# A change to a kernel

A Trainium2 kernel in raw Bass. Each change is traced through the code before it is run; then its result is given, and at the end why.

## The inputs

From the reference program:

~~~python
D_MODEL = 1024
BATCH = 1
SEQ = 256
DEPTH = 1
SB_HEADS = 8
SB_HEAD_DIM = 64
MLA_HEADS = 8
QK_NOPE_DIM = 64
QK_ROPE_DIM = 32
V_HEAD_DIM = 64
Q_LORA_RANK = 256
KV_LORA_RANK = 128
SB_WIDTH = SB_HEADS * SB_HEAD_DIM
MLA_WIDTH = MLA_HEADS * V_HEAD_DIM
D_MIX = SB_WIDTH + MLA_WIDTH
IN_COLS = 3 * SB_WIDTH + Q_LORA_RANK + KV_LORA_RANK + QK_ROPE_DIM
D_FF = 2816
CONV_WIDTH = 3
PLE_DIM = 256
Q_BLOCK = 128
ROPE_THETA = 10000.0
NORM_EPS = 1e-6
MAX_POS_OFFSET = 4096
CHUNK = 64
D_MIX_2 = D_MODEL
C_CONV = D_MIX_2 // 4
CONV_WIDTH_2 = 31
N_HEADS = 8
HEAD_DIM = 64
D_ATT = N_HEADS * HEAD_DIM
D_Q_LAT = 256
D_KV_LAT = 128
IDX_HEADS = 8
IDX_DIM = 64
TOPK_MAX = 256
C_POOL = D_MIX_2 // 4
POOL_WINDOWS = (2, 4, 8, 16)
POOL_GROUP = C_POOL // 4
N_GROUPS = 4
EXPERTS_PER_GROUP = 8
N_EXPERTS = N_GROUPS * EXPERTS_PER_GROUP
D_EXPERT = 512
MOE_BLOCK = 128
EPS = 1e-6
IN_SPLITS = (C_CONV, C_CONV, D_Q_LAT, D_KV_LAT, IDX_HEADS * IDX_DIM, IDX_DIM, IDX_HEADS, C_POOL)
def setup_inputs(seed=0):
    out = dict(first_inputs(seed))
    for name, value in second_inputs(seed + 1).items():
        if name != "x":
            out[name + "_2"] = value
    return out
def setup_inputs(seed=0):
    import zlib
    import numpy as np
    out = dict(_drawn_inputs(seed))
    spreads = {}
    factors = {'conv_b': 6.183,
     'g_ple_gate': 5.526,
     'b_ple_gate': 8.0,
     'norm1_g_2': 8.0,
     'conv_b_2': 52.749,
     'conv_ln_g_2': 8.0,
     'conv_ln_b_2': 50.986,
     'q_norm_g_2': 8.0,
     'kv_norm_g_2': 8.0,
     'w_uq_2': 3.159,
     'w_uk_2': 3.061,
     'pool_scale_2': 5.623,
     'norm2_g_2': 5.33,
     'router_g_b_2': 8.0,
     'router_e_b_2': 8.0}
    for name, (base, spread) in spreads.items():
        noise = np.random.default_rng([zlib.crc32(name.encode()), seed]).standard_normal(out[name].shape)
        drawn = base * np.exp(spread * noise) if base else spread * noise
        out[name] = __import__('jax').numpy.asarray(drawn.astype(out[name].dtype))
    for name, factor in factors.items():
        out[name] = (out[name] * factor).astype(out[name].dtype)
    return out
~~~

## The kernel

This version passes the check below. Parts that the changes do not touch are left out, as marked.

~~~python
import math
import itertools
import concourse.bass as bass
from concourse import mybir
from contextlib import ExitStack
import numpy as np
F32 = mybir.dt.float32
F32R = mybir.dt.float32r
I32 = mybir.dt.int32
ALU = mybir.AluOpType
ACT = mybir.ActivationFunctionType
AX = mybir.AxisListType
S = 256
NE = 32
GROUPS = NE // 4
RING = 7
SLOT = 4096
# ... lines 18 to 42 left out
STREAM = ([("win", 1), ("win", 3), ("win", 2), ("wqkv", 0)] + [("modw", j) for j in range(4, 10)] + [("wo", 0), ("wo", 1)]
# ... lines 44 to 47 left out
PLACE = dict(zip(STREAM, itertools.chain((1, 2, 3, 4, 5), itertools.cycle((0, 1, 2, 3, 6, 4, 5)))))
BEFORE = {x: y for i, x in enumerate(STREAM) for y in [z for z in STREAM[:i] if PLACE[z] == PLACE[x]][-1:]}
# ... lines 50 to 60 left out
    def then_inc(self, signal, *key):
        signal.value += signal.step
        signal.at[key[0] if len(key) == 1 else key] = signal.value
        if self.ins is not None:
            self.ins.then_inc(signal.sem, signal.step)
        return (signal.sem, signal.value)
class Program:
# ... lines 68 to 70 left out
    def wait_ge(self, *marks):
        for mark in marks:
            if mark is None:
                continue
            sem, value = mark
            if value > self.passed.get(id(sem), 0):
                self.passed[id(sem)] = value
                if self.e is not None:
                    self.e.wait_ge(sem, value)
    def matmul(self, o, l, r, start, stop):
        return Issue(self.e and self.e.matmul(o, l, r, start=start, stop=stop, skip_group_check=True))
# ... lines 82 to 107 left out
    def reduce(self, o, i, op):
        return Issue(self.e and self.e.tensor_reduce(o, i, AX.X, op))
# ... lines 110 to 112 left out
    def products_sum(self, o, a, b, total):
        return Issue(self.e and self.e.tensor_tensor_reduce(out=o, in0=a, in1=b, scale=1.0, scalar=0.0, op0=ALU.mult, op1=ALU.add,
                                                            accum_out=total))
    def dma_start(self, o, i):
        return Issue(self.e and self.e.dma_start(o, i))
def build(nc, A, out):
    with ExitStack() as ctx:
# ... lines 120 to 126 left out
        ring = sb("ring", [128, RING * SLOT])
# ... lines 128 to 132 left out
        sq = sb("sq", [128, 2048])
# ... lines 134 to 143 left out
        ps = ctx.enter_context(nc.psum_tensor("ps", [128, 8, 512], F32))
        made = {}
        def signals(name):
            made[name] = tuple(Signal(sem(f"{e}_{name}")) for e in ("pe", "act", "dve", "pool"))
# ... lines 148 to 154 left out
        pe_joint, act_joint, dve_joint, pool_joint = signals("joint")
        pe_up, act_up, dve_up, pool_up = signals("up")
        pe_down, act_down, dve_down, pool_down = signals("down")
        pe_gate, act_gate, dve_gate, pool_gate = signals("gate")
        pe_in2, act_in2, dve_in2, pool_in2 = signals("in2")
        pe_conv, act_conv, dve_conv, pool_conv = signals("conv")
        pe_out2, act_out2, dve_out2, pool_out2 = signals("out2")
        pe_route, act_route, dve_route, pool_route = signals("route")
        pe_exp, act_exp, dve_exp, pool_exp = signals("exp")
        pe_end, act_end, dve_end, pool_end = signals("end")
# ... lines 165 to 171 stand in the diff
        over_stored = Signal(sem("over_stored"), 16)
        def slot(name, j):
            i = PLACE[name, j]
            return ring[:, i * SLOT:(i + 1) * SLOT]
        def loaded(name, j, half=0):
            return ring_in[PLACE[name, j]][name, j, half]
# ... lines 178 to 185 left out
        def bank(b, lo=0, hi=512):
            return ps[:, b, lo:hi]
# ... lines 188 to 199 left out
        ident, ntri, ones = cn("ident"), cn("ntri"), cn("ones")
# ... lines 201 to 289 left out
        lg = ar[:, 0:72].rearrange("p (j n) -> p j n", n=36)
# ... lines 291 to 319 left out
        more.update({7 + i: [ar[:, 4096 + SLOT * i:4096 + SLOT * (i + 1)]] for i in range(3)})
        more.update({17: more[8], 18: more[9]})
        part8, whole = misc[:, 16:32], misc[:, 32:38]
        END = GROUPS - 1
# ... lines 324 to 328 left out
        def expert(j, lo, n):
            if j not in more:
                return slot("exps", j)[:, lo:lo + n]
            at = 0
            for m in more[j]:
                if at <= lo and lo + n <= at + m.shape[1]:
                    return m[:, lo - at:lo - at + n]
                at += m.shape[1]
        def expert_in(j):
# ... lines 338 to 355 stand in the diff
                for k, (x, ready) in enumerate(squares):
                    q = 32 * (k % 4)
# ... lines 358 to 363 stand in the diff
                return t
            def mod_half(j, kk, *free):
                mod_slot(j, *free, parts=(kk,))
            def mod_slot(j, *free, parts=(0, 1)):
                b = 4 if j > 7 else 5
                pe.wait_ge(loaded("modw", j), pool_mod["cond", j // 10], *free)
                for kk in parts:
# ... lines 371 to 377 left out
            def mod_total(s, *free):
                pe.wait_ge(dve_mod["sum", s], *free)
                for c in range(4):
                    t = pe.matmul(ps[:, 5, 4 * c:4 * c + 4], ar[:, modp + 128 * c:modp + 128 * c + 128], ident[:, 0:128:32], True, True)
                t.then_inc(pe_mod, "total", s)
# ... lines 383 to 388 left out
            for k in range(8):
                pe.wait_ge(landed[("w0", "w1", "w2", "w2", "w4", "w4", "w6", "w6")[k]]["all"], dve_in["h", k])
# ... lines 391 to 394 left out
            pe.wait_ge(landed["con"]["all"])
            column_sums(0, [(tile(sq, k), act_in["sq", k // 4]) for k in range(8)]).then_inc(pe_in, "sums")
            for k in range(8):
                _, wh, wl = part("k", k)
# ... lines 399 to 407 left out
                if k == 0:
                    pe.wait_ge(act_in["sums"])
                    pe.matmul(half(0, 1), ones, sd[:, 0, :], True, True).then_inc(pe_in, "total")
# ... lines 411 to 445 left out
            for k in range(8):
                _, wh, wl = part("lat", k)
# ... lines 448 to 459 left out
            for k in range(8):
                _, wh, wl = part("v", k)
# ... lines 462 to 486 left out
            for i in range(4):
                b = (4, 5, OB[1], OB[0])[i]
                pe.wait_ge(loaded("wqkv", 0), *((act_lat["root", 0], act_lat["root", 1]), (), (act_lat["v", 0],), (act_stick["o", 0],))[i])
# ... lines 490 to 548 left out
            pe.matmul(half(7, 1), ones, sd[:, 0, :], True, True).then_inc(pe_wo, "total", 0)
# ... lines 550 to 559 left out
            def out_products(j, n, ks):
                o = bank(2 * j + n)
                for k in ks:
                    _, wh, wl = wo_part(n, k)
# ... lines 564 to 571 left out
            for n in range(2):
                for j in range(2):
                    out_products(j, n, range(4))
                    if (j, n) == (0, 0):
# ... lines 576 to 578 left out
                        pe.matmul(half(5, 1), ones, sd[:, 1, :], True, True).then_inc(pe_wo, "total", 1)
# ... lines 580 to 591 left out
            def token_sums(name, b, *free):
                pe.wait_ge(*free)
                column_sums(b, [(tile(sq, k), act_joint[name, "xsq", k // 2]) for k in range(8)]).then_inc(pe_joint, name, "sums")
            def token_columns(name, b):
                pe.wait_ge(act_joint[name, "sums"])
# ... lines 597 to 628 left out
            def down(f, j, n):
# ... lines 630 to 633 left out
                if f == 0:
                    pe.wait_ge(act_joint["mix", "rroot"], dve_up["h", 7], dve_joint["mix", "x", 3])
# ... lines 636 to 647 left out
            def embed(j, n, *free):
                pe.wait_ge(loaded("wple", 0), landed["p"]["all"], *free)
# ... lines 650 to 653 left out
            def gate(j, n, k):
                _, wh, wl = gate_part(n, k)
                xh, xl = (fr[:, o + S * k + 128 * j:o + S * k + 128 * j + 128] for o in GX)
                o = bank(ZB[j, n])
                pe.wait_ge((pool_gate if ("lo", n, k) in POOL_GATE else dve_gate)["lo", n, k], dve_gate["x_lo", k])
# ... lines 659 to 663 left out
            to_features("ffn", (0, 1, 2, 3))
            embed(1, 0, dve_joint["ffn", "mt", 1, 0])
            embed(0, 1, act_gate["e", 0, 0])
            embed(1, 1, act_gate["e", 1, 0])
            mod_half(10, 0, dve_up["conv", 9, 1])
            pe.wait_ge(act_gate["e", 1, 1], dve_joint["ffn", "mt", 1, 1])
            for k in range(8):
                for j in range(2):
                    gate(j, 0, k)
                if k == 4:
                    token_sums("ffn", 3, dve_joint["ffn", "x", 7])
                    token_columns("ffn", 3)
# ... lines 676 to 691 stand in the diff
                return three_products(o, wh[:, c], wl[:, c], tile(fr, k, HH), tile(fr, k, HL), (0, 2, 1)[p], start, k == 7 and p == 2)
            for k in range(8):
                pe.wait_ge(act_in2["hi", 0, k], act_in2["hh", k])
                for p in range(3):
# ... lines 696 to 700 left out
            mod_total(2, act_gate["e", 0, 1])
# ... lines 702 to 705 left out
            for j in range(2):
                pe.wait_ge((act_joint["ple", "rroot"], dve_in2["h", 7])[j])
# ... lines 708 to 720 left out
            pe.wait_ge(loaded("win2", 2), act_in2["h", 7])
# ... lines 722 to 743 left out
            for j in range(2):
                pe.wait_ge(loaded("win2", 3))
# ... lines 746 to 760 left out
            for j in range(2):
                b = 4 if j == 0 else 6
                pe.wait_ge(loaded("wsm2", 0), act_conv["ckv"], dve_conv["ckv"] if j else None)
# ... lines 764 to 803 left out
            pe.wait_ge(loaded("wout2", 0), act_conv["mix", 1], act_conv["qa", 2])
# ... lines 805 to 825 left out
            pe.wait_ge(loaded("wout2", 1))
# ... lines 827 to 850 left out
            def token_major(n):
                for c in range(4):
                    k = 4 * (n % 2) + c
                    t = pe.transpose(ps[:, TOKB[n], 128 * c:128 * c + 128], xT[:, k * S + 128 * (n // 2):k * S + 128 * (n // 2) + 128], ident)
                t.then_inc(pe_route, "tokens", n)
            def over_tokens(i):
                for c in range(4):
# ... lines 858 to 860 left out
                    pe.matmul(bank(YB[i], 128 * c, 128 * c + 128), xT[:, k * S + 128 * (i // 2):k * S + 128 * (i // 2) + 128], ident,
# ... lines 862 to 865 left out
            for j in range(2):
                t = pe.matmul(ps[:, ST, S + j:S + j + 1], sums[:, 128 * j:128 * j + 128], ones[:, 0:1], True, True)
            t.then_inc(pe_route, "cols")
            for n in (2, 1, 3):
# ... lines 870 to 875 stand in the diff
            def gather(g, n):
                b = 2 + n
                pe.wait_ge(dve_exp["chosen", g, 1], dve_exp["y", g - 1 if n or g == 1 else g - 2, n], act_exp["row", 1, 0] if g == 4 and n == 0 else None)
                for c in range(4):
# ... lines 880 to 884 left out
            def first_gather(p):
                for k in (2 * p, 2 * p + 1):
                    b, c = (1, 128 * (k % 2)) if p == 2 else (2 + k % 2, 0)
                    for j in range(2):
# ... lines 889 to 891 left out
                        if k == 1:
                            pe.wait_ge(act_route["h", 1])
                        if p == 2:
                            pe.wait_ge(dve_route["mxc"], dve_exp["x", 0, 4] if k % 2 else None)
# ... lines 896 to 901 stand in the diff
            pe.matmul(ps[:, rk, 64:96], ones, M[:, 1, :], False, True).then_inc(pe_route, "count")
            def spread_row(i, c, free):
                for n in range(2):
                    pe.wait_ge(*free[n])
                    for k in range(4 * n, 4 * n + 4):
                        t = pe.matmul(bank(2 + n, 128 * (k % 4), 128 * (k % 4) + 128), c[:, k:k + 1].broadcast_to([128, 128]), ident,
# ... lines 908 to 913 left out
            for g in range(GROUPS):
                x0 = 1024 * (g % 2)
                for m in range(2):
                    for s in range(4):
# ... lines 918 to 922 left out
                        for kk in range(2):
# ... lines 924 to 927 left out
                            if k == 0 and g == 0 and m == 0:
                                pe.wait_ge(dve_route["lg", 1])
# ... lines 930 to 967 left out
                    spread_row(1, col("final_g", 0, 8), ((dve_exp["x", 3, 3],), (act_exp["x", 3, 7],)))
            pe.wait_ge(act_exp["aT", END], dve_exp["st", END])
            def end_sum(i):
                lo, n = END_PARTS[i]
# ... lines 972 to 982 stand in the diff
                    for q in range(4):
                        o = last_place(i) + column_place(i, q, k)
# ... lines 985 to 993 stand in the diff
            def rounded(name, k, signal):
                src, hi, _ = part(name, k)
                act.wait_ge(landed["k4"]["all"] if name == "k" and k > 3 else loaded("win", part_src[name][0]))
                act.copy(hi, src).then_inc(signal, "hi", name, k)
            for i in range(2):
                act.wait_ge(*((landed["x0"]["all"], landed["x2"]["all"]) if i == 0 else (landed["x4"]["all"],)))
# ... lines 1000 to 1003 left out
            act.wait_ge(landed["cols"]["all"])
# ... lines 1005 to 1011 left out
            act.wait_ge(pe_in["total"], dve_in["eps"])
            row_root(sd[:, 0, :], half(0, 1), 32 * 1024).then_inc(act_in, "root")
            for i, dst in enumerate((sinT, cosT)):
# ... lines 1015 to 1081 left out
            def shares(kind, i, s, scale):
                m = small[:, (i % 2) * 16:(i % 2) * 16 + 16]
                act.wait_ge(dve_soft[kind, "max", i])
                for par in range(2):
                    for lo, hi, c in ((0, 128, par), (128, 384, 2 + par)):
                        x = s[:, par * 384 + lo:par * 384 + hi]
                        act.activation(x, x, ACT.Exp, bias=m[:, 4 + c:5 + c], scale=scale,
                                       accum_out=m[:, 8 + c:9 + c]).then_inc(act_soft, kind, "exp", i)
# ... lines 1090 to 1092 left out
            def out_rounded(n, k):
                src, hi, _ = wo_part(n, k)
                act.wait_ge(loaded("wo", n), pe_soft["mla", "scores", 3])
# ... lines 1096 to 1111 left out
            def group_root(g):
                act.wait_ge(pe_wo["total", g])
# ... lines 1114 to 1146 left out
            def up_rounded(j, k):
                act.wait_ge(loaded("wup", j), pe_up[(8 * j + k - 4) // 8, (k - 4) % 8] if 8 * j + k > 3 else None)
                weight_rounded(8 * j + k, slot("wup", j)[:, 512 * k:512 * k + 512], act_up, "hi", j, k)
            def token_square(name, j, n, src):
                i = 2 * j + n
                act.activation(sq[:, 512 * i:512 * i + 512], src, ACT.Square, accum_out=partial[:, i:i + 1]).then_inc(act_joint, name, "sq", j, n)
# ... lines 1153 to 1222 left out
            def gate_rounded(n, k):
                src, hi, _ = gate_part(n, k)
# ... lines 1225 to 1249 left out
            for n in range(2):
                for j in range(2):
                    i = 2 * j + n
                    y = mt[:, 512 * i:512 * i + 512]
                    act.wait_ge(dve_gate["z", j, n])
                    act.activation(y, y, ACT.Sigmoid).then_inc(act_gate, "s", j, n)
                    if n and j:
                        act.activation(misc[:, 2:3], eps, ACT.Sqrt).then_inc(act_gate, "tables")
# ... lines 1258 to 1261 left out
            def second_rounded(j, k, *free):
                src, hi, _ = second_part(j, k)
                act.wait_ge(loaded("win2", j), *free)
# ... lines 1265 to 1279 left out
            for k in range(8):
                second_rounded(1, k, pe_in2["glu", k] if k < 7 else pe_in2["glu"])
                if k == 3:
                    src, hi, _ = key_parts()
                    act.wait_ge(loaded("win2", 2))
# ... lines 1285 to 1357 left out
            act.wait_ge(dve_route["rh"], pe_out2["logits", 7])
# ... lines 1359 to 1361 left out
            act.wait_ge(dve_route["gdiff"])
            act.activation(gdiff, gdiff, ACT.Exp).then_inc(act_route, "gexp")
            act.wait_ge(dve_route["diff"])
# ... lines 1365 to 1380 left out
            for g in range(GROUPS):
# ... lines 1382 to 1385 left out
                act.wait_ge(pe_exp["aT", g])
                act.copy(ar[:, aT:aT + 512], bank(0)).then_inc(act_exp, "aT", g)
                if g < END:
                    gathered(g + 1)
# ... lines 1390 to 1400 stand in the diff
            for j in range(2):
                act.wait_ge(dve_end["recip", j], dve_end["gain", 1])
                o = sq[:, 1024 * j:1024 * j + 512]
                act.copy(o, o, whole[:, 4 + j:5 + j]).then_inc(act_end, "out", j)
        def vector(dve):
# ... lines 1406 to 1408 left out
                dve.tensor_tensor(lo, src, hi.bitcast(F32), ALU.subtract).then_inc(signal, "lo", name, k)
            dve.memset(misc[:, 0:1], EPS).then_inc(dve_in, "eps")
            dve.memset(yT[:, 0:256], 0.0).then_inc(dve_in, "zeros")
            for i in range(2):
                for k in range(4 * i, 4 * i + 4):
                    dve.wait_ge(landed[("x0", "x0", "x2", "x2", "x4", "x4", "x4", "x4")[k]]["all"])
# ... lines 1415 to 1419 left out
            dve.wait_ge(landed["pos"]["all"])
            t = dve.tensor_copy(pf, pos_i[R2, :]).then_inc(dve_in, "pos")
            dve.wait_ge(t, landed["con"]["all"])
            t = dve.tensor_scalar(pf, pf, con[R2, CON["freq"][0]:CON["freq"][0] + 1], None, ALU.mult).then_inc(dve_in, "freq")
            for i, (add, dst) in enumerate(((0.0, sinT), (0.25, cosT))):
# ... lines 1425 to 1428 left out
                t = dve.tensor_scalar(kk, kk, MAGIC, MAGIC, ALU.add, ALU.subtract).then_inc(dve_in, "whole", i)
# ... lines 1430 to 1491 left out
            dve.wait_ge(dve_lat["r", 0], landed["cols"]["all"])
# ... lines 1493 to 1514 left out
            def maxima(kind, i, s, mask, scale):
# ... lines 1516 to 1519 left out
                dve.reduce(m[:, 0:2], s2[:, :, 0:128], ALU.max).then_inc(dve_soft, kind, "max0", i)
                t = dve.reduce(m[:, 2:4], s2[:, :, 128:384], ALU.max).then_inc(dve_soft, kind, "max1", i)
# ... lines 1522 to 1532 left out
            def mod_sum(s):
                j = (6, 8, 10)[s]
                dve.wait_ge(pe_mod["slot", j], pe_mod["slot", j + 1], pe_mod["total", s - 1] if s else None)
                dve.tensor_copy(ar[:, modp:modp + 512], bank(4 if s else 5)).then_inc(dve_mod, "sum", s)
            def mod_total(s):
# ... lines 1538 to 1540 left out
                dve.wait_ge(pe_mod["total", s], dve_mod["mod", 1] if s == 2 else None)
# ... lines 1542 to 1545 left out
                dve.tensor_tensor(lo, src, hi.bitcast(F32), ALU.subtract).then_inc(dve_wo, "lo", n, k)
# ... lines 1547 to 1668 left out
                dve.tensor_tensor(lo, down_src(f, n), hi.bitcast(F32), ALU.subtract).then_inc(dve_down, "lo", f, n)
# ... lines 1670 to 1688 left out
                dve.tensor_tensor(lo, src, hi.bitcast(F32), ALU.subtract).then_inc(dve_gate, "lo", 1, k)
# ... lines 1690 to 1717 left out
                dve.tensor_tensor(lo, src, hi.bitcast(F32), ALU.subtract).then_inc(dve_in2, "lo", j, k)
# ... lines 1719 to 1742 left out
                    dve.tensor_tensor(lo, src, hi.bitcast(F32), ALU.subtract).then_inc(dve_in2, "lo", 2)
# ... lines 1744 to 1795 left out
            dve.reduce(rsum, rwsh.rearrange("p (k n) -> p n k", n=36), ALU.add).then_inc(dve_out2, "rsum")
# ... lines 1797 to 1821 left out
            dve.reciprocal(r_h, misc[:, 112:114]).then_inc(dve_route, "rh")
            dve.wait_ge(pe_out2["logits", 7], dve_route["rh"], pool_conv["pm"], pool_conv["rwg"])
            for j in range(2):
                t = dve.scalar_tensor_tensor(lg[:, j, :], ps[:, LG, 36 * j:36 * j + 36], r_h[:, j:j + 1], rbias, ALU.mult, ALU.add).then_inc(
                    dve_route, "lg", j)
            dve.wait_ge(t)
            t = dve.reduce(gm[:, :, 0], lg[:, :, 0:4], ALU.max).then_inc(dve_route, "gm")
            dve.wait_ge(t)
            t = dve.tensor_tensor(goh, lg[:, :, 0:4], bc(gm, 4), ALU.is_equal).then_inc(dve_route, "gis")
            rv = cn("rev")[:, 0:4].rearrange("p (o n) -> p o n", o=1).broadcast_to([128, 2, 4])
            dve.wait_ge(t)
            t = dve.tensor_tensor(goh, goh, rv, ALU.mult).then_inc(dve_route, "grev")
            dve.wait_ge(t)
            t = dve.reduce(gm2[:, :, 0], goh, ALU.max).then_inc(dve_route, "gm2")
            dve.wait_ge(t)
            t = dve.tensor_tensor(goh, goh, bc(gm2, 4), ALU.is_equal).then_inc(dve_route, "goh")
            dve.tensor_tensor(gdiff, lg[:, :, 0:4], bc(gm, 4), ALU.subtract).then_inc(dve_route, "gdiff")
            dve.memset(few, 3.0e38).then_inc(dve_route, "few")
            dve.wait_ge(t)
            t = dve.tensor_scalar(away, goh, BIG, BIG, ALU.mult, ALU.subtract).then_inc(dve_route, "away")
            dve.wait_ge(t)
            t = dve.tensor_tensor(four(masked), four(lg[:, :, 4:36]), over_eight(away), ALU.add).then_inc(dve_route, "masked")
            dve.wait_ge(t)
            for j in range(2):
                t = dve.max(top[:, j, :], masked[:, j, :]).then_inc(dve_route, "top", j)
            dve.wait_ge(t)
            t = dve.tensor_copy(few[:, :, 0:2], top[:, :, 0:2]).then_inc(dve_route, "two")
            dve.wait_ge(t)
            for j in range(2):
                t = dve.match_replace(left[:, j, :], few[:, j, :], masked[:, j, :], GONE).then_inc(dve_route, "left", j)
            dve.wait_ge(t)
            t = dve.tensor_scalar(M, left, -3.3e38, None, ALU.is_le).then_inc(dve_route, "M")
            dve.tensor_scalar(low, cn("iota"), -1000.0, None, ALU.add).then_inc(dve_route, "low")
# ... lines 1855 to 1868 left out
            dve.wait_ge(pe_route["rank"], dve_route["low"])
            choose(0)
            t = dve.tensor_scalar(key2, ps[:, rk, 0:64], 1000.0, None, ALU.add).then_inc(dve_route, "key")
            dve.tensor_tensor(share, masked, bc(top[:, :, 0:1], 32), ALU.subtract).then_inc(dve_route, "diff")
# ... lines 1873 to 1875 left out
            t = dve.reduce(mxc, ps[:, rk, 64:96], ALU.max).then_inc(dve_route, "mxc")
            dve.wait_ge(t)
            dve.tensor_scalar(flag[:, :], mxc, 32.0, None, ALU.is_gt).then_inc(dve_route, "flag")
            dve.wait_ge(act_route["gexp"])
            dve.reduce(gs[:, :, 0], gdiff, ALU.add).then_inc(dve_route, "gs")
            dve.wait_ge(act_route["share"])
            t = dve.tensor_tensor(share, share, M, ALU.mult).then_inc(dve_route, "share")
            dve.wait_ge(t)
            t = dve.reduce(denom[:, :, 0], share, ALU.add).then_inc(dve_route, "denom")
            dve.wait_ge(t)
            t = dve.tensor_tensor(denom, denom, gs, ALU.mult).then_inc(dve_route, "both")
            dve.wait_ge(t)
            t = dve.reciprocal(denom, denom).then_inc(dve_route, "recip")
            dve.wait_ge(t)
            dve.tensor_tensor(G, share, bc(denom, 32), ALU.mult).then_inc(dve_route, "G")
# ... lines 1891 to 1894 left out
            for g in range(GROUPS):
                if 0 < g < END:
# ... lines 1897 to 1899 left out
                if 0 < g < END:
# ... lines 1901 to 1903 left out
                if g == END:
# ... lines 1905 to 1908 left out
                    dve.tensor_tensor(ar[:, ysb + o:ysb + o + 512], bank(2 + n), ar[:, G2ROW + o:G2ROW + o + 512], ALU.mult).then_inc(dve_exp, "y", g, n)
                if g == 0:
                    gathered(1)
            for i, (lo, n) in enumerate(END_PARTS):
# ... lines 1913 to 1926 stand in the diff
                dve.wait_ge(t)
                o = 1024 * j + 512
                dve.scalar_tensor_tensor(sq[:, o:o + 512], bank(YB[2 * j + 1]), whole[:, 4 + j:5 + j], ar[:, FROW + 512:FROW + 1024],
                                         ALU.mult, ALU.mult).then_inc(dve_end, "out", j)
        def gpsimd(pool):
# ... lines 1932 to 1991 left out
            pool.wait_ge(t, loaded("wsm2", 0))
# ... lines 1993 to 2010 left out
            for lo, src, c in ((0, p2, 0), (64, p4, 0), (0, p8, 1), (64, p16, 1)):
                o = CON["rcount"][0] + S * c
                pool.wait_ge(t, landed["rcount"]["all"])
# ... lines 2014 to 2024 left out
            for g in range(GROUPS):
                for j in range(2):
                    pool.wait_ge(t, dve_route["G"], dve_exp["chosen", g, 1], pe_exp["st", g - 2] if g > 1 else None)
                    t = pool.tensor_tensor(choice_part(SG, g, j), choice_part(S_, g, j), fours(G[:, j, 4 * g:4 * g + 4]),
                                           ALU.mult).then_inc(pool_exp, "weighed", g, j)
        def used(name, j, half=1):
            if name == "exps":
                return (pe_exp["slot", j, half] if j % 12 < 8 else pe_exp["slot", j],)
            if name == "wup":
                return (pe_up[j, 7],)
            if name == "wdown":
                return (pe_down[4 * j + 3, 1] if j < 5 else pe_down[21, 1, 1],)
            if name == "modw":
                return (dve_mod["column", 4 * j + 3] if j < 4 else pe_mod["slot", j],)
            return {
                ("win", 1): (pe_in["k", 7, 2],), ("win", 3): (pe_lat["lat", 7],), ("win", 2): (pe_lat["v7", 1],), ("wqkv", 0): (pe_lat["vm", 1],),
                ("wo", 0): (dve_wo["lo", 0, 7], pool_wo["lo", 0, 2]), ("wo", 1): (dve_wo["lo", 1, 6], pool_wo["lo", 1, 7]),
                ("wple", 0): (pe_gate["e", 1, 1],), ("wgate", 0): (pool_gate["lo", 0, 7],),
                ("wgate", 1): (dve_gate["lo", 1, 6], pool_gate["lo", 1, 7]), ("win2", 0): (pe_in2["glu"],), ("win2", 1): (pe_in2["qi", 1],),
                ("win2", 2): (pe_conv["ckv"],), ("win2", 3): (pe_conv["pool"],), ("wsm2", 0): (pe_conv["vd", 1], pool_conv["rw"]),
                ("wout2", 0): (pe_out2["tile", 3],), ("wout2", 1): (pe_out2["tile", 7],)}[name, j]
        def sync(sp):
            for n, o, i in (("x0", xg[:, 0:520], A["xg"][:, 0:520]),
# ... lines 2048 to 2052 left out
                sp.dma_start(o, i).then_inc(landed[n], "all")
            def ring_load(name, j):
                n = {("win", 3): 3584, ("wqkv", 0): 3072, ("wdown", 5): 2048, ("wple", 0): 2048, ("win2", 3): 2048,
                     ("wsm2", 0): 3104}.get((name, j), SLOT)
                if name == "exps" and j in (12, 13):
                    for h in range(2):
                        sp.wait_ge(*used(*BEFORE[name, j], h))
                        sp.dma_start(slot(name, j)[:, 2048 * h:2048 * h + 2048],
                                     A[name][j][:, 2048 * h:2048 * h + 2048]).then_inc(ring_in[PLACE[name, j]], name, j, h)
                    return
                if (name, j) == ("modw", 5):
                    sp.wait_ge(pe_in["q", 7])
                elif (name, j) in BEFORE:
                    sp.wait_ge(*used(*BEFORE[name, j]))
                if (name, j) == ("win", 1):
                    n = 2048
                    sp.dma_start(slot(name, j)[:, 0:n], A[name][j][:, 0:n]).then_inc(ring_in[PLACE[name, j]], name, j, 0)
                    sp.dma_start(slot(name, j)[:, n:SLOT], A[name][j][:, n:SLOT]).then_inc(landed["k4"], "all")
                    return
                sp.dma_start(slot(name, j)[:, 0:n], A[name][j][:, 0:n]).then_inc(ring_in[PLACE[name, j]], name, j, 0)
            def more_load(j, name, *free):
                lo = 0
                sp.wait_ge(*free)
                for o in more[j]:
# ... lines 2077 to 2083 stand in the diff
                    sp.dma_start(ar[:, brow:brow + 1024], A["brow"]).then_inc(landed["brow"], "all")
                ring_load(name, j)
                if (name, j) == ("wqkv", 0):
                    sp.dma_start(con[:, rco:rco + 512], A["con"][:, rco:rco + 512]).then_inc(landed["rcount"], "all")
                if (name, j) == ("wup", 2):
                    sp.wait_ge(pe_joint["mix", "sums"])
                    sp.dma_start(sq[:, 0:1024], A["crow"]).then_inc(landed["crow"], "all")
                if (name, j) == ("exps", 4):
                    more_load(3, "more3", pe_conv["qu", 1], dve_in2["glu"])
                elif (name, j) == ("exps", 5):
                    more_load(7, "more7", pe_out2["pool", 1], pe_out2["rbias"], pe_soft["dsa", "values", 3], act_out2["at", 0], act_out2["at", 1],
                              dve_conv["tap", 30, 1], pool_conv["pm"], pool_conv["rwg"], dve_out2["rbias"], act_out2["pool", 1])
                    for i in (8, 9, 6):
                        more_load(i, f"more{i}")
# ... lines 2098 to 2108 stand in the diff
        gT, grow, gbc, oa, osl, kept = 1024, 1536, 2048, 2560, 4608, 7936
        gTt = ar[0:32, gT:gT + S]
        def over_row(ex):
            o = grow + S * (ex % 2)
# ... lines 2113 to 2122 left out
        def over_sync(sp):
            for ex in range(NE):
                for s in range(12):
                    n = 12 * ex + s
                    sp.wait_ge(over_pe[("slot",) + divmod(n - RING, 12)] if n >= RING else None)
                    o = SLOT * (n % RING)
                    sp.dma_start(ring[:, o:o + SLOT], A["exps"][12 * (ex // 4) + s]).then_inc(over_in[n % RING], ex, s)
            for j in range(2):
                sp.wait_ge(over_dve["out", j, 0], over_dve["out", j, 1])
                sp.dma_start(out[:, 1024 * j:1024 * j + 1024], sq[:, 1024 * j:1024 * j + 1024]).then_inc(over_stored, "all")
# ... lines 2133 to 2177 left out
        def over_scalar(act):
# ... lines 2179 to 2194 left out
            for j in range(2):
                for n in range(2):
                    act.wait_ge(over_pe["sum", 1, 1], over_dve["clear", j])
                    act.activation(hT[:, 1024 * j + 512 * n:1024 * j + 512 * n + 512], bank(YB[2 * j + n]), ACT.Square,
                                   accum_out=part8[:, 8 * j + n:8 * j + n + 1]).then_inc(over_act, "sq", j, n)
            act.wait_ge(over_dve["total"])
            act.activation(whole[:, 2:4], whole[:, 0:2], ACT.Sqrt, bias=eps, scale=1.0 / 1024).then_inc(over_act, "root")
        def over_vector(dve):
# ... lines 2203 to 2216 left out
            for j in range(2):
                dve.memset(part8[:, 8 * j:8 * j + 5], 0.0).then_inc(over_dve, "clear", j)
            dve.wait_ge(over_act["sq", 1, 1])
            t = dve.reduce(whole[:, 0:2], part8.rearrange("p (j i) -> p j i", i=8)[:, :, 0:5], ALU.add).then_inc(over_dve, "total")
            dve.wait_ge(t, over_act["root"])
            t = dve.reciprocal(whole[:, 4:6], whole[:, 2:4]).then_inc(over_dve, "recip")
# ... lines 2223 to 2232 left out
        def when_flagged(p, over):
            e = p.e
            p.wait_ge(dve_route["flag"])
# ... lines 2236 to 2257 left out
        def _(e):
# ... lines 2259 to 2263 left out
        def _(e):
# ... lines 2265 to 2268 left out
        def _(e):
# ... lines 2270 to 2273 left out
        def _(e):
# ... lines 2275 to 2278 left out
        def _(e):
# ... lines 2280 to 2292 left out
def lay_out(I):
# ... lines 2294 to 2297 left out
    A = {}
# ... lines 2299 to 2303 left out
    parts = {
# ... lines 2305 to 2352 left out
    A["modw"] = np.stack([w[:, 512 * t:512 * t + 512].reshape(1024, 4, 128).transpose(2, 1, 0).reshape(128, SLOT) for t in range(4)]
                         + [_rows(w[256 * t:256 * t + 256, 2048 * i:2048 * i + 2048]).reshape(128, SLOT) for i in range(1, 3) for t in range(4)])
    w = L["w_in_2"]
    ki = w[:, 1408:1472]
    pad = np.zeros((1024, 56), np.float32)
    A["win2"] = _slots([w[:, 0:512], w[:, 896:1408], np.concatenate([ki, w[:, 1472:1480], pad, w[:, 512:896]], 1), w[:, 1480:1736]])
    sm = np.zeros((1, 128, SLOT), np.float32)
    sm[0, :, 0:1024] = _rows(L["w_uq_2"].reshape(256, 512)).reshape(128, -1)
# ... lines 2361 to 2363 left out
    sm[0, :, 2048:2560] = L["w_uv_2"].reshape(128, 512)
    for g in range(4):
        lo = 64 * (g % 2)
        sm[0, lo:lo + 64, 2848 + 128 * (g // 2) + lo:2848 + 128 * (g // 2) + lo + 64] = L["pool_w_2"][g]
    sm[0, :, 2560:2848] = _rows(np.concatenate([L["router_g_w_2"], L["router_e_w_2"].reshape(1024, 32)], 1)).reshape(128, -1)
    A["wsm2"] = sm
    A["wout2"] = _slots([L["w_out_2"][:, 0:512], L["w_out_2"][:, 512:1024]])
    ex = np.empty((NE // 4, 12, 128, 4, 1024), np.float32)
    for i, nm in enumerate(("exp_w1_2", "exp_w3_2")):
        w = L[nm].reshape(NE // 4, 4, 4, 2, 128, 512)
# ... lines 2374 to 2382 stand in the diff
    import concourse.bacc as _bacc
    from concourse.bass_utils import run_bass_kernel_spmd as _run
    nc = _bacc.Bacc("TRN2", target_bir_lowering=False, num_devices=1, dynamic_dma_scratch_size=1024)
    arrays, aps = {}, {}
    for name, a in lay_out(inputs).items():
        a = np.ascontiguousarray(a)
# ... lines 2389 to 2393 left out
    y = np.asarray(r.results[0]["out_0"])
    return np.ascontiguousarray(y.reshape(128, 2, 1024).transpose(1, 0, 2).reshape(1, S, 1024))
~~~

## The check

Each version is built for the chip and then run in the instruction-level simulator with its race detector on. The run must end, and the outputs must be finite and agree with the reference within bounds. A version can fail by a data race, a semaphore race, a deadlock, NaN or inf, wrong values, a read of memory that it has not written, or a refusal by the build. The simulator fills memory that was never written with NaN and refuses most reads of bytes that still belong to an earlier tile.

## Change 1, to the kernel above

~~~diff
--- before.py
+++ after.py
@@ -165,7 +165,7 @@
         ring_in = [Signal(sem(f"ring{i}_in"), 16) for i in range(RING)]
         landed = {n: Signal(sem(f"{n}_in"), 16) for n in (
             ["x0", "x2", "x4", "w0", "w1", "w2", "w4", "w6", "cols", "con", "rcount", "k4", "pos", "p", "brow", "crow"]
-            + ["more3", "more6", "more7", "more8", "more9", "again17", "again18", "last0", "last1", "last2"])}
+            + ["more3", "more6", "more7", "more8", "more9", "again17", "again18", "last0", "last1", "last2", "last3", "last4"])}
         stored = Signal(sem("stored"), 16)
         over_pe, over_act, over_dve = (Signal(sem(f"over_{e}")) for e in ("pe", "act", "dve"))
         over_in = [Signal(sem(f"over_ring{i}"), 16) for i in range(RING)]
@@ -338,18 +338,19 @@
             if j in more:
                 return landed[f"again{j}" if j > 11 else f"more{j}"]["all"]
             return loaded("exps", j, int(j in (12, 13)))
-        END_PARTS = ((0, 256), (256, 256), (512, 256), (768, 128), (896, 64), (960, 64))
+        END_PARTS = ((0, 256), (256, 256), (512, 128), (640, 128), (768, 128), (896, 64), (960, 64))
+        END_SQUARES = ((0, 0, 256), (1, 256, 256), (3, 512, 256), (4, 768, 128), (6, 896, 128))
         def column_place(i, q, k):
             n = END_PARTS[i][1]
             return 4 * n * q + n * k
         def last_place(i):
-            if i < 3:
-                return PLACE["exps", 12 * END + 8 + i] * SLOT
-            return PLACE["exps", 12 * END + 11] * SLOT + (0, 2048, 3072)[i - 3]
+            return PLACE["exps", 12 * END + (8, 9, 10, 10, 11, 11, 11)[i]] * SLOT + (0, 0, 0, 2048, 0, 2048, 3072)[i]
         def over_columns(c, q, k, m):
-            if c < 3:
+            if c < 2:
                 return ((0, 128, column_place(c, q, k) + 128 * m),)
-            return (((0, 128, column_place(3, q, k)),), ((0, 64, 2048 + column_place(4, q, k)), (64, 64, 3072 + column_place(5, q, k))))[m]
+            if c == 2 or m == 0:
+                return ((0, 128, 2048 * m + column_place(2, q, k)),)
+            return ((0, 64, 2048 + column_place(5, q, k)), (64, 64, 3072 + column_place(6, q, k)))
         def tensor(pe):
             def column_sums(b, squares):
                 n = len(squares)
@@ -358,6 +359,9 @@
                     pe.wait_ge(ready)
                     t = pe.matmul(ps[q:q + 32, b, 0:S], ones[:, 0:32], x, k < 4, k >= n - 4)
                 return t
+            def idle_products(n, b):
+                for _ in range(n):
+                    pe.matmul(bank(b, 256, 384), ident, ident, True, True)
             def turned_over(b, r):
                 for j in range(2):
                     t = pe.matmul(bank(b, 128 * j, 128 * j + 128), r[:, j:j + 1].broadcast_to([128, 128]), ident, True, True)
@@ -676,16 +680,19 @@
             for j in range(2):
                 for k in range(8):
                     gate(j, 1, k)
-            pe.wait_ge(act_joint["ffn", "rroot"], dve_gate["z", 0, 0], dve_gate["z", 1, 0])
+            pe.wait_ge(act_joint["ffn", "rroot"], dve_gate["z", 0, 0], dve_gate["z", 1, 0], act_gate["e", 0, 1])
             to_features("ple", (2, 3, 6, 7, 0, 1), (0,), apart=True)
             mod_half(10, 1)
+            idle_products(10, 5)
             to_features("ple", (2, 3, 6, 7, 0, 1), (1,), apart=True)
             mod_half(11, 0)
             token_sums("ple", 2, dve_joint["ple", "x", 1])
+            idle_products(3, 5)
             token_columns("ple", 2)
             mod_half(11, 1)
             pe.wait_ge(dve_joint["ple", "rrecip"], dve_joint["ple", "x", 3])
             turned_over(3, misc[:, 126:128]).then_inc(pe_joint, "ple", "over")
+            idle_products(7, 5)
             pe.wait_ge(loaded("win2", 0), dve_gate["z", 0, 1], dve_gate["z", 1, 1])
             def second_products(o, j, k, c, p, start):
                 _, wh, wl = second_part(j, k)
@@ -870,6 +877,7 @@
                 token_major(n)
             for i in (2, 3):
                 over_tokens(i)
+            idle_products(3, 0)
             pe.wait_ge(dve_route["M"], act_route["root"])
             pe.matmul(ps[:, rk, 0:64], ut, M.rearrange("p j n -> p (j n)"), True, False)
             pe.matmul(ps[:, rk, 32:64], ones, M[:, 0, :], False, True).then_inc(pe_route, "rank")
@@ -896,6 +904,7 @@
                         t = pe.matmul(bank(b, c, c + 128), yT[:, 1024 * j + 128 * k:1024 * j + 128 * k + 128], choice(S_, 0)[:, j, :],
                                       j == 0, j == 1)
                     t.then_inc(pe_exp, "gather", 0, k)
+            idle_products(2, 0)
             first_gather(0)
             pe.wait_ge(dve_route["key"])
             pe.matmul(ps[:, rk, 64:96], ones, M[:, 0, :], False, False)
@@ -972,11 +981,12 @@
                 pe.wait_ge(dve_end["y", i])
                 for j in range(2):
                     o = ps[:, YB[2 * j + lo // 512], lo % 512:lo % 512 + n]
-                    pe.wait_ge(act_end["sq", j, i - 1] if i else None)
+                    pe.wait_ge(act_end["sq", j, i - 1] if i in (1, 4, 5) else None)
                     pe.matmul(o, ar[:, st + 128 * j:st + 128 * j + 128], ar[:, ysb + lo:ysb + lo + n],
                               False, True).then_inc(pe_end, "sum", j, i)
-            for i, (_, n) in enumerate(END_PARTS):
-                pe.wait_ge(loaded("exps", 12 * END + 8 + i) if i < 3 else landed[f"last{i - 3}"]["all"],
+            def end_products(i):
+                n = END_PARTS[i][1]
+                pe.wait_ge(loaded("exps", 12 * END + 8 + i) if i < 2 else landed[f"last{i - 2}"]["all"],
                            dve_end["y", i - 2] if i > 1 else None)
                 b = 2 + i % 2
                 for k in range(4):
@@ -985,9 +995,19 @@
                         t = pe.matmul(ps[32 * q:32 * q + 32, b, 0:n], ar[:, aT + 128 * k + 32 * q:aT + 128 * k + 32 * q + 32],
                                       ring[:, o:o + n], k == 0, k == 3)
                 t.then_inc(pe_end, "y", i)
-                if i:
+            end_products(0)
+            end_products(1)
+            end_sum(0)
+            end_sum(1)
+            end_products(2)
+            end_products(3)
+            end_sum(2)
+            end_sum(3)
+            for i in (4, 5, 6):
+                end_products(i)
+                if i > 4:
                     end_sum(i - 1)
-            end_sum(5)
+            end_sum(6)
         def scalar(act):
             def row_root(o, i, dim):
                 return act.activation(o, i, ACT.Sqrt, bias=eps, scale=1.0 / dim)
@@ -1390,11 +1410,11 @@
                 if g == 2:
                     row(1, FROW)
             act.tables("sqrt_and_others")
-            for i, (lo, n) in enumerate(END_PARTS):
+            for e, (i, lo, n) in enumerate(END_SQUARES):
                 for j in range(2):
                     act.wait_ge(pe_end["sum", j, i])
                     act.activation(hT[:, 1024 * j + lo:1024 * j + lo + n], ps[:, YB[2 * j + lo // 512], lo % 512:lo % 512 + n], ACT.Square,
-                                   accum_out=part8[:, 8 * j + i:8 * j + i + 1]).then_inc(act_end, "sq", j, i)
+                                   accum_out=part8[:, 8 * j + e:8 * j + e + 1]).then_inc(act_end, "sq", j, i)
             for j in range(2):
                 act.wait_ge(dve_end["total", j])
                 row_root(whole[:, 2 + j:3 + j], whole[:, j:j + 1], 1024).then_inc(act_end, "root", j)
@@ -1913,14 +1933,14 @@
                 y = ar[:, ysb + lo:ysb + lo + n]
                 dve.wait_ge(pe_end["y", i], pe_exp["sum", END - 1, 1, 1])
                 dve.tensor_tensor(y, ps[:, 2 + i % 2, 0:n], ar[:, G2ROW + lo:G2ROW + lo + n], ALU.mult).then_inc(dve_end, "y", i)
-                if i == 1:
+                if i == 3:
                     dve.wait_ge(act_exp["row", 1, 1], pe_exp["slot", 12 * END + 7, 1])
                     for j in range(2):
                         dve.wait_ge(act_end["sq", j, 1])
                         dve.tensor_tensor(sq[:, 1024 * j:1024 * j + 512], bank(YB[2 * j]), ar[:, FROW:FROW + 512], ALU.mult).then_inc(dve_end, "gain", j)
             for j in range(2):
-                dve.wait_ge(act_end["sq", j, 5])
-                dve.reduce(whole[:, j:j + 1], part8[:, 8 * j:8 * j + 6], ALU.add).then_inc(dve_end, "total", j)
+                dve.wait_ge(act_end["sq", j, 6])
+                dve.reduce(whole[:, j:j + 1], part8[:, 8 * j:8 * j + 5], ALU.add).then_inc(dve_end, "total", j)
             for j in range(2):
                 dve.wait_ge(act_end["root", j])
                 t = dve.reciprocal(whole[:, 4 + j:5 + j], whole[:, 2 + j:3 + j]).then_inc(dve_end, "recip", j)
@@ -2077,7 +2097,7 @@
                     n = o.shape[1]
                     sp.dma_start(o, A["exps"][j][:, lo:lo + n]).then_inc(landed[name], "all")
                     lo += n
-            for name, j in STREAM[:-1]:
+            for name, j in STREAM[:-2]:
                 if (name, j) == ("wple", 0):
                     sp.wait_ge(pe_up[10, 7])
                     sp.dma_start(ar[:, pT:pT + 512], A["pT"]).then_inc(landed["p"], "all")
@@ -2098,11 +2118,14 @@
                 elif (name, j) == ("exps", 16):
                     for i in (17, 18):
                         more_load(i, f"again{i}", *used("exps", i - 9))
-            j = 12 * END + 11
+            j = 12 * END + 10
             sp.wait_ge(*used(*BEFORE["exps", j]))
-            for i, (lo, hi) in enumerate(((0, 2048), (2048, 3072), (3072, 4096))):
-                o = last_place(3 + i)
-                sp.dma_start(ring[:, o:o + hi - lo], A["exps"][j][:, lo:hi]).then_inc(landed[f"last{i}"], "all")
+            for i, lo, n in ((2, 0, 2048), (3, 2048, 2048), (4, 4096, 2048), (5, 6144, 1024), (6, 7168, 1024)):
+                if i == 4:
+                    j = 12 * END + 11
+                    sp.wait_ge(*used(*BEFORE["exps", j]))
+                o, lo = last_place(i), lo % SLOT
+                sp.dma_start(ring[:, o:o + n], A["exps"][j][:, lo:lo + n]).then_inc(landed[f"last{i - 2}"], "all")
             for j in range(2):
                 sp.wait_ge(act_end["out", j], dve_end["out", j])
                 sp.dma_start(out[:, 1024 * j:1024 * j + 1024], sq[:, 1024 * j:1024 * j + 1024]).then_inc(stored, "out", j)
@@ -2374,9 +2397,9 @@
         ex[:, 4 * i:4 * i + 4] = w.transpose(0, 2, 4, 3, 1, 5).reshape(NE // 4, 4, 128, 4, 1024)
     ex[:, 8:12] = L["exp_w2_2"].reshape(NE // 4, 4, 4, 128, 1024).transpose(0, 2, 3, 1, 4)
     w = L["exp_w2_2"].reshape(NE // 4, 4, 4, 128, 4, 256)[-1].transpose(3, 2, 0, 1, 4)
-    ex[-1, 8:11] = w[0:3].reshape(3, 128, 4, 1024)
-    w = w[3].reshape(128, 16, 256)
-    ex[-1, 11] = np.concatenate([w[:, :, lo:hi].reshape(128, -1) for lo, hi in ((0, 128), (128, 192), (192, 256))], 1).reshape(128, 4, 1024)
+    ex[-1, 8:10] = w[0:2].reshape(2, 128, 4, 1024)
+    for j, parts in ((2, ((0, 128), (128, 256))), (3, ((0, 128), (128, 192), (192, 256)))):
+        ex[-1, 8 + j] = np.concatenate([w[j].reshape(128, 16, 256)[:, :, lo:hi].reshape(128, -1) for lo, hi in parts], 1).reshape(128, 4, 1024)
     A["exps"] = ex.reshape(3 * NE, 128, SLOT)
     return A
 def kernel(**inputs):
~~~

### Trace

1. The hunks, in order:
- `landed` gains `last3`, `last4`: two more DMA semaphores.
- `END_PARTS` goes from 6 to 7 parts. `END_SQUARES` is new (5 entries), and `last_place` and `over_columns` are remapped.
- `idle_products(n, b)` is new: matmuls of `ident` by `ident` into `bank(b, 256, 384)`.
- The "ple" block gains a wait on `act_gate["e", 0, 1]` and idle products in bank 5 (10, 3, 7).
- The route block gains 3 idle products in bank 0 before the wait for `M`, and 2 before `first_gather(0)`.
- The PE end section has new order and waits; the ACT squares follow `END_SQUARES`; the DVE moves "gain" to i == 3 and sums 5 columns of `part8`.
- SP streams `STREAM[:-2]` and splits the loads of expert slots 94 and 95.
- `lay_out` re-cuts slot 94.

2. Host layout and loads. END = 7, so the slots are 92 to 95. `w[j].reshape(128, 16, 256)` has index 4q+k. Slot 94 holds columns 0:128 at bytes of elements 0..2047, then 128:256 at 2048..4095. Slot 95 holds widths 128, 64, 64 at 0, 2048, 3072. `last_place` adds (0, 0, 0, 2048, 0, 2048, 3072) to slots (8, 9, 10, 10, 11, 11, 11). The SP loop gives `lo % SLOT` = 0, 2048, 0, 2048, 3072 with n = 2048, 2048, 2048, 1024, 1024. These agree. `column_place(2, q, k)` = 512q+128k, top 1920, plus 128 = 2048. For n = 64 the top is 960+64 = 1024. Closed.

3. Does every wait name a signal with that key? `end_products(i)` uses `loaded` for 92 and 93 and `last0..last4` for i = 2..6. SP increments `last{i - 2}` for i = 2..6. Each DMA has its own semaphore. `j` is 94 until i == 4, then 95, each after `used(*BEFORE[...])`, so the slots are free before the writes. That the last two STREAM entries are 94 and 95 is in left-out lines; the old `[:-1]` with 95 loaded apart fits it. Closed as far as printed.

4. Over path: c < 2 uses width 256 plus 128m. c = 2 uses 2048m + 512q+128k. c = 3 with m = 0 uses offset 0, with m = 1 the two 64-wide pieces at 2048 and 3072. All match step 2.

5. End order by hand: P0 P1 S0 S1 P2 P3 S2 S3 P4 P5 S4 P6 S5 S6. Products go to banks 2 and 3 alternately. P2 waits y0, P3 y1, P4 y2, P5 y3, P6 y4, so each bank's DVE reader is done. S_i waits y_i. Every part is summed once.

6. Sum banks: parts 0, 1 lie in `YB[2j]`, parts 2..6 in `YB[2j+1]`. Can PE write while ACT squares? S1 waits sq 0. S2 starts a bank with no reader. S3 follows S2 and ACT reads only after sum 3. S4 waits sq 3, S5 waits sq 4, S6 follows S5 with ACT held until sum 6. The keys waited on (0, 3, 4) are all made by `END_SQUARES`. No bank conflict.

7. Is there a cycle around "gain"? DVE does y0..y3, then waits sq[j, 1]. That needs sum[j, 1], which PE issues before P2 and which needs only y1 and sq[j, 0]. S2 and S3 need y2 and y3, already issued. S4 needs y4, after gain, which needs nothing from S4. No deadlock. Gain reads `YB[2j]` after ACT's last read of that bank.

8. Norm sum: e runs 0..4 into `part8[:, 8j+e]`, with widths 256+256+256+128+128 = 1024. DVE waits sq[j, 6], the last one, and reduces 8j..8j+4. Every column read was written. The final "out" reads `YB[2j+1]` after sq[j, 6]. Closed.

9. Idle products in bank 5. Who else uses it? `mod_slot` puts j = 10, 11 in bank 4; `to_features("ple", ...)` uses 2, 3, 6, 7, 0, 1; `token_sums` bank 2; `turned_over` bank 3. `mod_total(2, act_gate["e", 0, 1])` writes bank 5 and waits for that same reader, which the new wait also covers before the first idle product. The table `ZB` is left out, so whether z[j, 1] sits in bank 5 is not shown. The operands are the fp32 identity, 128 by 128, legal as elsewhere; start=True closes its own group.

10. Idle products in bank 0: which tile is there? `first_gather` with p == 2 writes bank 1 after `mxc`, which reads `rk`, so rk is bank 1. Gathers use 2 and 3. `aT` is in bank 0. The first expert product waits `dve_route["lg", 1]`, which suggests that `LG` is the bank of m = 0, plausibly bank 0. Could DVE still read `ps[:, LG, 0:72]` while the 3 idle products write columns 256:384? The Trainium skill's PSUM page says a bank collides whatever the columns, and that `first_mm` clears bits but not data. So the bytes stay right; only ordering matters.

11. Printed `token_major` contains no wait. `over_tokens` has left-out lines where a wait may stand, and `LG` itself is left out. In time, 12 transposes and 8 matmuls stand between "cols" and the idle products, while DVE reads `LG` soon after `rh`. This is a possible conflict, not a shown one. It stays open.

12. The second pair, 2 products in bank 0, follows the wait on `dve_route["M"]`, which DVE issues through waits chained after `lg`. So `LG` is finished there. `rk` is in bank 1, so the DVE read of the rank is not met. The next bank 0 user is a later PE product in the same queue, starting its own group. Closed.

13. Correction to step 9: `pe.wait_ge(act_gate["e", 1, 1], ...)` before the gate loop probably already covers "e", 0, 1 on the same counter. The new wait is then redundant and harmless.

14. Weighing: layout, loads, end order, squares and gain all close. The riskiest new access is the three idle products in bank 0 before the wait for `M`. No printed line closes it, but it touches no live column, and its conflict rests on unseen bank constants and a long PE queue ahead of it. The forecast is a pass, with a PSUM bank conflict as the main alternative.

Verdict before the run: it passes the check (chance of passing: 66 in 100).

### Result

The version failed with a data race.

~~~text
PsumBankConflict: PSUM bank conflict (core 0): PE WRITE(ps) and the earlier DVE READ(ps) both use PSUM bank 0, partitions 0-31, and nothing orders them: the earlier instruction is DVE instruction #699 and engine PE is only synchronized with DVE instructions through #696.
Prior Instruction I-10607 : DVE TensorScalarPtr out=[dt.float32@ar_set+36:[[17408, 128], [1, 36]]] in=[dt.float32@ps_set+36:[[4096, 128], [1, 36]], dt.float32@misc_set+115:[[304, 128], [1, 1]], dt.float32@cols_set+388:[[424, 128], [1, 36]]] op0=AluOpType.mult reverse0=False op1=AluOpType.add reverse1=False apply_transpose=False is_tensor_scalar_addr=False is_scalar_tensor_tensor=True is_tensor_tensor_scan=False negate_second_output=False  update:S[dve_route]++1
Current Instruction I-4265 :  PE Matmult out=[dt.float32@ps_set+256:[[4096, 128], [1, 128]]] in=[dt.float32@con_set:[[946, 128], [1, 128]], dt.float32@con_set:[[946, 128], [1, 128]]] start_tensor_calc=True stop_tensor_calc=True tile_size=(128, 128) tile_position=(0, 0) 
  Fil
~~~

## Trying a fix

Step 11 left this fault open. PE `idle_products(3, 0)`, at `ps_set+256`, meets DVE #699, the `lg` read for j = 1 at `ps_set+36`, both in bank 0; PE knows DVE only through #696. PE needs `dve_route["lg", 1]` first; step 12's later pair has it through `M`.

~~~diff
--- before.py
+++ after.py
@@ -878,4 +878,5 @@
             for i in (2, 3):
                 over_tokens(i)
+            pe.wait_ge(dve_route["lg", 1])
             idle_products(3, 0)
             pe.wait_ge(dve_route["M"], act_route["root"])
~~~

The count of `lg` for j = 1 follows both DVE reads of bank 0, so the three products start after them. No cycle is added: PE's next wait, on `M`, already depends on `lg`, and nothing printed waits for the idle products. A reader of bank 0 on ACT in a left-out line, or a fault further on in the new end order, could still show. Those hidden faults are the main risk. Chance of passing: 84 in 100.

The patched version passed the check.

The run confirms that the wait on `dve_route["lg", 1]` orders the reported pair, and that no further fault in the change stops the check; the patched version was not run on a chip. The wait cures the fault and keeps every hunk. It gives up only a start of these three products before the routing-logit reads are done; they may still run before `M` is ready.

## Why change 1 failed

The deciding rule is the one on the Trainium skill's PSUM page: two engines may not access one bank in the same 32-partition quadrant at once, whatever columns they use.

Before the change, `pe.wait_ge(dve_route["M"], act_route["root"])` protected the logits, since `M` follows `lg` in the DVE chain.

A chip is exposed too: the page says that hardware does not arbitrate, raises `PSUM_COLLISION`, and that colliding readers mostly get wrong data.

The trace in hindsight. Step 10 found the pair and cited the bank rule, then said "the bytes stay right; only ordering matters", although the PSUM page says that colliding readers mostly get wrong data. Step 11 kept the pair open but leaned on the PE work queued ahead, which is time and not an order. Step 14 named the conflict as the main alternative, yet forecast a pass with "it touches no live column", against the rule already cited.

The printed `if k == 0 and g == 0 and m == 0: pe.wait_ge(dve_route["lg", 1])` named the DVE read to clear before a later use of a bank. There the earlier wait for `M` already covers it; the three idle products stood ahead of both waits.

Step 10's reason for rk in bank 1 is unsound: `mxc` guards the p == 2 gather there, which makes it likely only, and step 12 leans on the same unproved place. Step 9 says that `start=True` closes a group, but it opens one; `stop=True` closes it. Step 9 also leaves `ZB` open; the patched version keeps those bank 5 products, and its run raised no conflict.

To carry over. When a PE write to PSUM is added or moved ahead of a wait, list every ScalarE and VectorE access to that bank in the quadrants it writes, and find the wait, direct or through other waits, that orders each one before or after it; disjoint columns and a long queue ahead order nothing.
